# A change to a kernel

A Trainium2 kernel in raw Bass. Each change is traced through the code before it is run; then its result is given, and at the end why.

## The inputs

From the reference program:

~~~python
D_MODEL = 1024
BATCH = 1
SEQ = 256
DEPTH = 1
MIX_WIDTH = D_MODEL
MLSTM_WIDTH = MIX_WIDTH // 2
MLSTM_HEADS = 4
MLSTM_HEAD_DIM = MLSTM_WIDTH // MLSTM_HEADS
MLSTM_CHUNK = 128
MLSTM_M_INIT = -1e30
HYENA_WIDTH = MIX_WIDTH - MLSTM_WIDTH
HYENA_GROUPS = 4
HYENA_GROUP_DIM = HYENA_WIDTH // HYENA_GROUPS
HYENA_ORDER = 2
HYENA_DIRS = 2
HYENA_BANDS = 16
HYENA_EMB_DIM = 1 + 2 * HYENA_BANDS
HYENA_FILTER_HIDDEN = 64
HYENA_WINDOW_SHIFT = 0.05
HYENA_SLOW_DECAY = -math.log(1e-2) / 1.5
HYENA_FAST_DECAY = -math.log(1e-2) / 0.3
SHORT_CONV = 3
N_GATE_COLS = 4 * MLSTM_HEADS
PROJ_COLS = 4 * MLSTM_WIDTH + N_GATE_COLS + (HYENA_ORDER + 1) * HYENA_WIDTH
N_EXPERTS = 16
EC_CAPACITY_FACTOR = 2
EXPERT_FF = 2 * D_MODEL
RMS_EPS = 1e-6
DEPTH_2 = 2
CTX_LEN = 256
GRID_W = 64
HEAD_DIM = 64
NA_HEADS = 6
NA_WIN_ROWS = 8
NA_WIN_COLS = 16
GLA_HEADS = 4
GLA_DK = 32
GLA_DV = 64
GLA_RANK = 16
GLA_GATE_NORM = 16.0
GLA_CHUNK = 64
GQA_Q_HEADS = 6
GQA_KV_HEADS = 2
Q_BLOCK = 128
def setup_inputs(seed=0):
    out = dict(first_inputs(seed))
    for name, value in second_inputs(seed + 1).items():
        if name != "x":
            out[name + "_2"] = value
    return out
def setup_inputs(seed=0):
    import zlib
    import numpy as np
    out = dict(_drawn_inputs(seed))
    spreads = {}
    factors = {'g_mix': 4.938,
     'conv_qk_b': 23.071,
     'mlstm_norm_g': 8.0,
     'hy_freq': 3.54,
     'hyena_norm_g': 5.263,
     'g_ffn': 3.836,
     'g_final': 3.102,
     'ctx_2': 4.089,
     'b_ada_2': 5.517,
     'na_rpb_2': 64.0,
     'gla_wa2_2': 6.03,
     'gla_ba_2': 57.158,
     'gla_norm_w_2': 8.0,
     'gqa_qnorm_w_2': 8.0,
     'gqa_knorm_w_2': 8.0}
    for name, (base, spread) in spreads.items():
        noise = np.random.default_rng([zlib.crc32(name.encode()), seed]).standard_normal(out[name].shape)
        drawn = base * np.exp(spread * noise) if base else spread * noise
        out[name] = jnp.asarray(drawn.astype(out[name].dtype))
    for name, factor in factors.items():
        out[name] = (out[name] * factor).astype(out[name].dtype)
    return out
~~~

## The kernel

This version passes the check below. Parts that the changes do not touch are left out, as marked.

~~~python
from contextlib import ExitStack
import concourse.bass as bass
from concourse import mybir
import numpy as np
ALU = mybir.AluOpType
ACT = mybir.ActivationFunctionType
AX = mybir.AxisListType
F32 = mybir.dt.float32
P = 128
D = 1024
KD = D // P
T = 256
# ... lines 13 to 16 left out
NE = 16
# ... lines 18 to 24 left out
ALPHA = 4.0 ** 0.25
NB = 8
ALL_BANKS = tuple(range(NB))
# ... lines 28 to 31 left out
X, C = 0, 1
# ... lines 33 to 41 left out
    at, out = 0, {}
# ... lines 43 to 113 left out
def build(nc, I, out):
    ctx = ExitStack()
    with ctx:
        def sb(name, shape):
            return ctx.enter_context(nc.sbuf_tensor(name, shape, F32))
        def sem(name):
            return ctx.enter_context(nc.semaphore(name))
# ... lines 121 to 127 left out
        XC = sb("XC", [P, KD, 2 * T])
        xT = XC[:, :, 0:T]
        arena = sb("arena", [P, 28700])
        def at(start, *shape):
            n = int(np.prod(shape))
            v = arena[:, start:start + n]
            if len(shape) == 2:
                v = v.rearrange("p (a b) -> p a b", b=shape[1])
            if len(shape) == 3:
                v = v.rearrange("p (a b c) -> p a b c", b=shape[1], c=shape[2])
            return v
        def pc(name, j=0, n=1):
            a = pcol[name][0] + j
            return par[:, a:a + n]
        def tb(name):
            return tab[:, slice(*tcol[name])]
        ident, ones = tb("ident"), tb("ones")
# ... lines 145 to 151 left out
        def KS(o, which, n, k=1):
# ... lines 153 to 169 left out
        T1 = at(23600, 8 * T)
# ... lines 171 to 176 left out
        rs = at(27328, T)
# ... lines 178 to 196 left out
        htok = at(2048, TT, D)
# ... lines 198 to 204 left out
        ysb = at(26112, D)
# ... lines 206 to 212 left out
        wa2 = at(1408, 4, P).rearrange("p (l d) x -> p l d x", l=2)
        mod2 = mod2early
# ... lines 215 to 220 stand in the diff
        gav = at(5248, 6, P)
        mu, rs2 = at(6016, T), at(6272, T)
        sga = at(6016, 2, 2 * T)
        nak, gak, nav = at(12288, 3, 3 * T), at(14592, 2, 3 * T), at(16128, 6, 384)
        naq, gaq, glqk, glv = at(18432, 3, T), at(19200, 3, T), at(19968, 2, T), at(20480, 2, T)
# ... lines 226 to 228 left out
        HID = at(18432, 22, T)
        gsq = at(6016, 2, T)
        grt = at(6528, 2, T)
        khat, ktok = at(22272, 2, T), at(22784, 4, P)
        WW = at(24064, 42, 64)
# ... lines 234 to 240 stand in the diff
        og = [og_x, at(17920, 2, T)]
        AB2 = [at(9216, 2, T), at(21760, 2, T)]
# ... lines 243 to 249 left out
        PT = [[XC[:, 4 * e:4 * e + 4, T:2 * T] for e in range(2)], [U[:, 4 * e:4 * e + 4, :] for e in range(2)]]
# ... lines 251 to 255 left out
        ps = [ctx.enter_context(nc.psum_tensor(f"ps{b}", [P, 512], F32)) for b in range(NB)]
        full = [sem(f"full{b}") for b in range(NB)]
        free = [sem(f"free{b}") for b in range(NB)]
        place = {}
        turn_of, uses = {}, [0] * NB
        def open_bank(pe, name, banks=ALL_BANKS):
            assert name not in place, name
            n = turn_of[banks] = turn_of.get(banks, -1) + 1
            b = banks[n % len(banks)]
            use = uses[b]
            uses[b] += 1
            place[name] = (b, use)
            if use:
                pe.wait_ge(free[b], use)
            return ps[b]
        def close_bank(ins, name):
            ins.then_inc(full[place[name][0]], 1)
        def read_bank(eng, name):
            b, use = place[name]
            eng.wait_ge(full[b], use + 1)
            return ps[b]
        def chain(eng, own):
# ... lines 278 to 281 left out
            def step(ins, sem=None, frees=None):
                if frees is not None:
                    b, use = place[frees]
                    sem, value = free[b], use + 1
                else:
                    sem = sem or own
                    value = count(sem)
                ins.then_inc(sem, 1)
                eng.wait_ge(sem, value)
            def tell(sem):
                count(sem)
                eng.sem_inc(sem, 1)
# ... lines 294 to 298 left out
        landed = [sem(f"landed{i}") for i in range(LANES)]
# ... lines 300 to 321 stand in the diff
        sg_ready, hid_done, hdt_ready = sem("gate_silu_ready"), sem("hidden_done"), sem("hidden_by_feature")
# ... lines 323 to 332 left out
        (ab_ready, u_ready, lr_ready, zb_ready, abs_ready, log_ready, sums_ready, gsq_ready, gsqrt_ready,
         groot_ready, gnorm_ready, nm_ready, pe_ready, pn_ready, pt_ready, res_ready,
# ... lines 335 to 340 stand in the diff
            return w.rearrange("(k p) n -> p k n", p=P)[:, :, a:a + n]
# ... lines 342 to 346 left out
        stream = [(f"ada{j}", ada_slot(w_ada, j)) for j in range(5)]
        for j, (n, a) in enumerate((("q", 0), ("k", 512), ("v", 1024), ("o", 1536), ("x1", 2064), ("x2", 2576), ("z", 3088))):
            stream += [(n, cols(w_in, a, 512)), (f"ada{5 + j}", ada_slot(w_ada, 5 + j))]
        stream += [(f"ada0_{j}", ada_slot(I["w_ada_2"][0], j)) for j in range(12)]
        late = [(f"ada1_{j}", ada_slot(I["w_ada_2"][1], j)) for j in range(12)]
        stream += late[:6] + [(f"out{j}", cols(w_out, 512 * j, 512)) for j in range(2)] + late[6:]
        n_before = len(stream)
        GROUPS = NE // 4
        UNITS = 8
        def second(l, st):
# ... lines 357 to 359 left out
            part = {n: cols(wi, a, w) for n, a, w in
                    (("gl_g", 1664, 288), ("gl_lr", 1920, 32), ("gl_qkv", 1152, 512), ("gl_kv", 1280, 384), ("ga_q", 1952, 384),
                     ("ga_kv", 2336, 256), ("na_q", 0, 384), ("na_k", 384, 384), ("na_v", 768, 384))}
# ... lines 363 to 384 left out
        for stage, name in (("gla1", "gl_kv"), ("gqa_kv1", "ga_kv"), ("na_k1", "na_k"), ("na_v1", "na_v")):
# ... lines 386 to 388 left out
        for g in range(GROUPS):
# ... lines 390 to 393 left out
        for s, (kind, i) in enumerate(STEPS):
            if kind == "down":
                g = i // 8
                w = I["w_down"][0, 4 * g:4 * g + 4].rearrange("e (f p) n -> p f e n", p=P)
                stream += [(f"down{g}_{f}", w[:, f]) for f in (2 * (i % 8), 2 * (i % 8) + 1)]
            else:
                e = i // 2
                w = I["w_" + kind][0, e].rearrange("(k p) n -> p k n", p=P)
                stream += [(f"{kind}{e}_{h}", w[:, 2 * h:2 * h + 2, :]) for h in (2 * (i % 2), 2 * (i % 2) + 1)]
            if s in CTX_AT:
                stream += CTX_STAGES[CTX_AT[s]][1]
# ... lines 405 to 411 stand in the diff
            def run(s):
# ... lines 413 to 421 left out
        place_of, after = [], []
        top = 0
        for n, (name, src) in enumerate(stream):
# ... lines 425 to 451 left out
        def pe_second(pe, take, release, release_with):
# ... lines 453 to 459 left out
            def project(item, spec, banks, parts=1, st=None, turn=None, kt=KD):
                held = {}
                for h in range(parts):
                    w = take(item if parts == 1 else item[:-2] + "ab"[h] + item[-2:])
                    for name, regions in spec:
                        if h == 0:
                            held[name] = open_bank(pe, name, banks)
                        for r, (rows_, region) in enumerate(regions):
                            last = all(r2[1] <= rows_[0] or rows_[1] <= r2[0] for r2, _ in regions[r + 1:])
                            for kk in range(kt // parts):
                                k = h * (kt // parts) + kk
                                if turn is not None and name == spec[0][0] and r == 0:
                                    pe.wait_ge(u_ready[st], KD * turn + k + 1)
# ... lines 473 to 480 left out
            def whole(parts):
                for _ in parts:
                    assert False
# ... lines 484 to 525 left out
            def na_qk(name, N, banks, parts=1):
                spec = [(f"na_{name}0{N}", [features(0, 0), features(T, P)]), (f"na_{name}1{N}", [features(0, 2 * P)])]
                return project(f"na_{name}{N}", spec, banks, parts)
            def na_v(N, banks, parts=1):
# ... lines 530 to 595 left out
                b = open_bank(pe, "gls" + N, banks)
                close_bank(mm(b[:], tb2("half64"), gsq.rearrange("p c t -> p (c t)"), start=True, stop=True), "gls" + N)
# ... lines 598 to 604 stand in the diff
                N, bk = "c0", CTX_BANKS
                def parts(stage, work):
# ... lines 607 to 620 left out
                yield from parts("na_q", na_qk("q", N, bk, 2))
                yield "na_q"
                yield from parts("na_k", na_qk("k", N, bk, 2))
# ... lines 624 to 645 left out
                def turn(n):
# ... lines 647 to 680 left out
                def mean(r):
                    b = open_bank(pe, f"lm{r}{N}", bk)
                    for k in range(KD):
                        pe.wait_ge(res_ready[C], KD * r + k + 1)
                        m = mm(b[:, 0:T], ones, XC[:, k, T:2 * T], start=(k == 0), stop=(k == KD - 1))
                    close_bank(m, f"lm{r}{N}")
# ... lines 687 to 695 left out
                pe.wait_ge(hj_ready[C], 11)
                b = [open_bank(pe, f"fr{i}_{N}", bk) for i in range(4)]
                for j in range(11):
# ... lines 699 to 708 left out
                    else:
                        release_with(f"fr3_{N}")
                    yield f"fr{j}"
                mean(1)
                yield "mean1"
                variance(C, 1, 0, N, bk)
                yield "var1"
                N = "c1"
                whole(gates(C, 1, N, bk, 2))
# ... lines 718 to 724 left out
                yield from parts("na_k1", na_qk("k", N, bk, 2))
                head_roots(C, N, bk, 1, 3)
                yield "na_k1"
                keys_turned(1, N, bk)
                yield from parts("na_v1", na_v(N, bk, 2))
# ... lines 730 to 737 stand in the diff
                whole(gqa_q(N, bk))
                for n in range(3):
                    level(n, X, 1 + l, N, GLA_BANKS)
                whole(gqa_kv(N, bk))
                for n in range(3, 6):
# ... lines 743 to 749 stand in the diff
                head_roots(X, N, bk, 0, 2 * l + 1)
                head_roots(X, N, bk, 1, 2 * l + 2)
                gla_out(X, 1 + l, N, bk)
                whole(na_v(N, bk))
# ... lines 754 to 781 left out
                def turn(n):
# ... lines 783 to 798 left out
                for j in range(NU // 4):
                    if 4 * j + 4 < NU:
                        scores(j + 1)
                    turn(4 * j)
                    turn(4 * j + 1)
                    if j:
                        values(j - 1)
                    turn(4 * j + 2)
                    turn(4 * j + 3)
# ... lines 808 to 814 stand in the diff
                    if k == KD - 1:
                        close_bank(m, name)
                def tile(b, w, c, src, turn=None, kt=KD):
                    for k in range(kt):
                        if turn is not None:
                            pe.wait_ge(u_ready[X], KD * turn + k + 1)
                        m = mm(b, w[:, k, c:c + P], src[:, k, :], start=(k == 0), stop=(k == kt - 1))
                    return m
                for m_ in range(KD):
                    if m_ % 4 == 0:
                        w = take(f"wo{m_ // 4}{N}")
                    b = open_bank(pe, f"wo{m_}_{N}")
                    close_bank(tile(b[:, 0:T], w, P * (m_ % 4), oT[X]), f"wo{m_}_{N}")
                    if m_ % 4 == 3:
# ... lines 829 to 841 stand in the diff
                for m_ in range(KD):
                    w = take(f"fo{m_}{N}")
                    b = open_bank(pe, f"fo{m_}_{N}")
                    close_bank(tile(b[:, 0:T], w, 0, HID, kt=22), f"fo{m_}_{N}")
# ... lines 846 to 853 stand in the diff
        def _(pe):
            mm = nc.tensor.matmul
            taken = [0]
            def take(name):
                n = taken[0]
                assert stream[n][0] == name, (stream[n][0], name)
                taken[0] += 1
                pe.wait_ge(landed[n % LANES], landing[n])
                return slot(n, stream[n][1])
            def release(ins):
                ins.then_inc(drained, 1)
                freed.append((drained, 1 + sum(s is drained for s, _ in freed)))
            def release_with(name):
                b, use = place[name]
                freed.append((full[b], use + 1))
# ... lines 869 to 905 left out
            def sums(name, src, count):
                pe.wait_ge(sq_ready, count)
                b = open_bank(pe, name, MIX_BANKS)
                for k in range(KD):
                    m = mm(b[:, 0:T], ones, src[:, k, :], start=(k == 0), stop=(k == KD - 1))
                close_bank(m, name)
# ... lines 912 to 916 left out
            pe.wait_ge(hid_ready, 1)
# ... lines 918 to 920 left out
            pe.wait_ge(hid_ready, 2)
# ... lines 922 to 931 left out
            for o in range(2):
                pe.wait_ge(ks_ready, 2 * (o + 1))
# ... lines 934 to 946 left out
            T1v = T1.rearrange("p (a b) -> p a b", b=T)
# ... lines 948 to 980 left out
            for t in range(TT):
                for d in range(2):
                    o = b[:, 8 * t + 4 * d:8 * t + 4 * d + 4]
                    whole = (t == 1) == (d == 0)
# ... lines 985 to 1160 left out
            for s, (kind, i) in enumerate(STEPS):
# ... lines 1162 to 1177 left out
                    down(g, 2 * p, dn)
                    down(g, 2 * p + 1, dn)
# ... lines 1180 to 1186 stand in the diff
            def a(out_, in_, f, **kw):
                return nc.scalar.activation(out_, in_, f, **kw)
            def a_rows(name, j):
# ... lines 1190 to 1195 left out
                step(a(stages[name][:, j % 2, :], b[:], ACT.Copy), frees=f"row_{name}{j}")
# ... lines 1197 to 1199 left out
            for i in range(2):
# ... lines 1201 to 1203 left out
                step(a((hid, hid2)[i][0:64, :], hid2[0:64, :], ACT.Sin), hid_ready)
# ... lines 1205 to 1215 left out
            def root(name, out_, n, k):
                read_bank(act, name)
                step(a(out_, ps[place[name][0]][:, 0:n], ACT.Sqrt, scale=1.0 / D, bias=tb("eps")), frees=name)
                tell(root_ready)
# ... lines 1220 to 1230 left out
            act.wait_ge(g_ready, 1)
# ... lines 1232 to 1284 left out
        def act_moe(act, step, tell, ada2, context):
            a = nc.scalar.activation
            def root(name):
                b = read_bank(act, name)
                step(a(rs, b[:, 0:T], ACT.Sqrt, scale=1.0 / D, bias=tb("eps")), frees=name)
                tell(root_ready)
# ... lines 1291 to 1300 left out
            for k in range(KD):
                b = read_bank(act, f"xs{k}")
                step(a(xs[:, k, :], b[:], ACT.Copy), frees=f"xs{k}")
                tell(xs_ready)
            for g2 in range(2):
                b = read_bank(act, f"ct{g2}")
                step(a(CT[:, 2 * g2:2 * g2 + 2, :], b[:].rearrange("p (a b) -> p a b", a=2), ACT.Copy), frees=f"ct{g2}")
                tell(ct_ready)
            def silu(e):
                for u in range(2):
                    b = read_bank(act, f"gu{e}{u}")
                    step(a(hidm[u], b[:, 0:T], ACT.Silu), sg_ready)
            def by_feature(e):
                b = read_bank(act, f"hd{e}")
                step(a(hdT[:, e % 4].rearrange("p f s -> p (f s)"), b[:], ACT.Copy), frees=f"hd{e}")
# ... lines 1316 to 1318 left out
            for s, (kind, i) in enumerate(STEPS):
# ... lines 1320 to 1322 left out
                    silu(i // 2)
# ... lines 1324 to 1330 stand in the diff
            T1v = T1.rearrange("p (a b) -> p a b", b=T)
            if k != 1:
                step(tt(T1v, src, src, ALU.mult), sq_ready)
            if k == 3:
                read_bank(dve, "col_ada0_2")
            step(stt(out=A1, in0=scale, scalar=1.0, in1=gain, op0=ALU.add, op1=ALU.mult))
            dve.wait_ge(root_ready, k)
            step(v.reciprocal(rs, rs))
            for j in range(KD):
                step(stt(out=hT[:, j, :], in0=src[:, j, :], scalar=A1[:, j:j + 1], in1=rs, op0=ALU.mult, op1=ALU.mult))
                step(ts(hT[:, j, :], hT[:, j, :], shift[:, j:j + 1], None, ALU.add))
            tell(h_ready)
        def dve_mixers(dve, step, tell):
            v = nc.vector
            tt, ts, stt = v.tensor_tensor, v.tensor_scalar, v.scalar_tensor_tensor
            def turned(name, j):
                b = read_bank(dve, f"col_{name}{j}")
                if name == "ada":
                    step(tt(mod[:, 16 * j:16 * j + 16].rearrange("p (g i) -> p g i", i=4), b[:, 0:16].rearrange("p (i g) -> p g i", g=4),
                            pc("b_ada", 16 * j, 16).rearrange("p (g i) -> p g i", i=4), ALU.add), frees=f"col_{name}{j}")
# ... lines 1351 to 1362 left out
            for i in range(2):
                b = read_bank(dve, f"hid{i + 1}")
                if i:
                    ada1()
                    dve.wait_ge(hid_ready, 1)
# ... lines 1368 to 1404 left out
            T1v = T1.rearrange("p (a b) -> p a b", b=T)
# ... lines 1406 to 1434 left out
            dve.wait_ge(g_ln, 1)
# ... lines 1436 to 1557 left out
            dve.wait_ge(root_ready, 2)
# ... lines 1559 to 1571 left out
        def dve_moe(dve, step, tell, ada2, context):
            v = nc.vector
            tt, ts, stt = v.tensor_tensor, v.tensor_scalar, v.scalar_tensor_tensor
# ... lines 1575 to 1601 left out
            for t in range(TT):
                step(ts(sel[:, t].rearrange("p e s -> p (e s)"), which[:], tb("token")[:, t:t + 1], None, ALU.is_equal), frees="best0" if t else None)
            tell(sel_ready)
# ... lines 1605 to 1616 stand in the diff
            ctx_stage = stages_of(context())
            for s, (kind, i) in enumerate(STEPS):
# ... lines 1619 to 1625 left out
                elif kind == "gate" and g and i % UNITS < 4:
                    added(g - 1, i % UNITS)
                elif kind == "down" and i % 8 == 7:
                    for n in range(2):
                        b = read_bank(dve, f"dn{g}{n}")
# ... lines 1631 to 1641 stand in the diff
                step(stt(out=xT[:, j, :], in0=xT[:, j, :], scalar=pc("g_final", j), in1=rs, op0=ALU.mult, op1=ALU.mult), x3_ready)
        def act_second(act, step, tell):
            a = nc.scalar.activation
            def evac(name, dst, f=ACT.Copy, o=0, n=2 * T, width=P, frees=True, **kw):
# ... lines 1646 to 1650 left out
            def modulate(st, k):
                step(a(U[:, k, :], ctx_x[st][:, k, :], ACT.Identity, scale=A2[st][:, k:k + 1], bias=B2[st][:, k:k + 1]), u_ready[st])
            def gates(st, l, N):
                evac("gl_lr" + N, gllr[0:32, :], n=T, width=32)
                tell(lr_ready[st])
                if st == X or l == 0:
                    evac("gl_g" + N, glg, ACT.Silu)
            def gla(st, l, N):
                if st == X or l == 0:
                    evac("gl_qk" + N, glqk[:, 0, :], n=T, frees=False, scale=32 ** -0.5)
# ... lines 1661 to 1683 left out
            def head_roots(st, N, q):
                c, n = ((0, 3), (3, 2))[q]
                b = read_bank(act, f"gn{q}{N}")
                step(a(grow[st][0:64, c:c + n, :], b[0:64, 0:P * n].rearrange("p (c t) -> p c t", c=n), ACT.Sqrt,
                       scale=1 / 64, bias=tb("eps")[0:64]), frees=f"gn{q}{N}")
                tell(gsqrt_ready[st])
            def na_q(N):
                evac("na_q0" + N, naq[:, 0:2, :], scale=0.125)
                evac("na_q1" + N, naq[:, 2, :], n=T, scale=0.125)
            def na_k(st, l, N):
                evac("na_k0" + N, nak[:, 0:2, kslice(st, l)])
                evac("na_k1" + N, nak[:, 2, kslice(st, l)], n=T)
            def na_v(st, l, N):
# ... lines 1697 to 1699 left out
            def key_decays(l):
                act.wait_ge(sums_ready[C], l + 1)
                for d in range(2):
                    b = B[C + l][:, d, :]
                    step(a(khat[:, d, :], b, ACT.Exp, scale=-1.0, bias=b[:, T - 1:T] if d == 0 else b[:, 0:1]))
# ... lines 1705 to 1715 left out
            def gla_squares(st, run):
                act.wait_ge(og_ready, run + 1)
                step(a(gsq, og[st], ACT.Square), osq_ready)
            def gla_roots(st, N):
# ... lines 1720 to 1730 stand in the diff
            def remodulate(st, l, r):
                for k in range(KD):
                    act.wait_ge(xhat_ready[st], KD * (2 * l + r) + k + 1)
                    modulate(st, k)
            def context():
                N = "c0"
                act.wait_ge(ab_ready[C], 1)
# ... lines 1738 to 1783 left out
                def soft(n):
# ... lines 1785 to 1787 left out
                    for e in range(2):
                        step(a(Prc[:, n % 2, e, :], b[:, T * e:T * e + T], ACT.Exp, scale=1.0 if kind == "na" else 0.125,
                               bias=nmc[:, n % 2, e:e + 1], accum_out=smc[:, n % 2, e:e + 1]), frees=f"sc{n}{N}" if e else None)
# ... lines 1791 to 1809 left out
                for j in range(6):
                    yield f"fa{j}_a"
                    for i in range(2 if j < 5 else 1):
                        x = 2 * j + i
                        if x >= 2:
                            act.wait_ge(hj_ready[C], x - 1)
# ... lines 1816 to 1849 left out
            def latent(l):
# ... lines 1851 to 1867 left out
                for n in range(5, 8):
# ... lines 1869 to 1875 stand in the diff
                gla_roots(X, N)
                def soft(n):
# ... lines 1878 to 1880 left out
                    step(a(Pr[n % 8], b[:], ACT.Exp, scale=1.0 if kind == "na" else 0.125,
                           bias=nm[:, n % 8:n % 8 + 1], accum_out=sm[:, n % 8:n % 8 + 1]), frees=f"sc{n}{N}")
# ... lines 1883 to 1900 left out
                    turned(n + 3)
# ... lines 1902 to 1908 stand in the diff
                    tell(sga_ready[X])
                centred_squares(X, l, 1, N)
                norm_root(X, l, 1, N)
# ... lines 1912 to 1918 stand in the diff
            return context, first_modulation, latent
        def dve_second(dve, step, tell):
            v = nc.vector
            tt, ts, stt = v.tensor_tensor, v.tensor_scalar, v.scalar_tensor_tensor
            def enlarge(st):
                for k in range(KD):
                    dve.wait_ge(u_ready[st], k + 1)
                    x = ctx_x[st][:, k, :]
                    step(ts(x, x, ALPHA, None, ALU.mult))
            def gate_sums(st, l):
# ... lines 1929 to 1931 left out
                step(stt(out=AB2[st], in0=la[i], scalar=-1.0, in1=la[i], op0=ALU.mult, op1=ALU.max), abs_ready[st])
                dve.wait_ge(log_ready[st], l + 1)
                step(stt(out=la[i], in0=la[i], scalar=0.0, in1=AB2[st], op0=ALU.min, op1=ALU.subtract))
                step(ts(la[i], la[i], 1 / 16, None, ALU.mult))
# ... lines 1936 to 1945 left out
            def head_normed(st, l, N, q):
                ks = kslice(st, l)
# ... lines 1948 to 1985 left out
            def diagonal_blocks(st, run, N):
                for h in range(4):
# ... lines 1988 to 1992 left out
                    step(v.tensor_reduce(lr, lv.rearrange("p t (v x) -> p t x v", v=6), AX.X, ALU.add))
# ... lines 1994 to 2003 left out
            def gla_normed(st, run, l):
                dve.wait_ge(oroot_ready, run + 1)
                step(v.reciprocal(grt, grt))
                step(stt(out=og[st], in0=og[st], scalar=pc(f"gla_norm_{l}"), in1=grt, op0=ALU.mult, op1=ALU.mult))
                step(tt(oT[st][:, 3:5, :], og[st], glg, ALU.mult))
            def residual(st, l, name, m, o, gate, last):
                b = read_bank(dve, name)
                x = ctx_x[st][:, m, :]
# ... lines 2012 to 2029 stand in the diff
                step(v.reciprocal(rs2, rs2))
                for m in range(KD):
                    x = ctx_x[st][:, m, :]
                    step(stt(out=x, in0=x, scalar=pc(f"ln{r + 1}_g_{l}", m), in1=rs2, op0=ALU.mult, op1=ALU.mult), xhat_ready[st])
            def carried(st, l, r):
                n = 2 * l + r
                for m in range(KD):
                    x = ctx_x[st][:, m, :]
                    dve.wait_ge(u_ready[st], KD * (n + 1) + m + 1)
                    step(ts(x, x, ALPHA, AB_[st][:, m:m + 1], ALU.mult, ALU.add))
            def context():
                N = "c0"
                step(ts(A2[C], mod2[:, 0, 8:16, C], 1.0, None, ALU.add))
                step(v.tensor_copy(B2[C], mod2[:, 0, 0:8, C]), ab_ready[C])
# ... lines 2044 to 2120 left out
                for j in range(6):
                    for n in ("fa{}_a", "fa{}", "fb{}_a"):
                        yield n.format(j)
                    for i in range(2 if j < 5 else 1):
                        x = 2 * j + i
                        dve.wait_ge(sga_ready[C], x + 1)
# ... lines 2127 to 2154 left out
                state(1, N)
                yield "state1"
# ... lines 2157 to 2162 stand in the diff
                    level(n, X, 1 + l)
                dve.wait_ge(qe_exp, l + 1)
# ... lines 2165 to 2175 left out
                def largest(n):
# ... lines 2177 to 2180 left out
                    step(ts(m, m, -1.0 if kind == "na" else -0.125, None, ALU.mult), nm_ready[X])
# ... lines 2182 to 2185 left out
                def output(j):
                    kind, hp, _, _ = UNITS2[4 * j]
                    b = read_bank(dve, f"ov{j}{N}")
                    step(v.tensor_copy(oT[X][:, (0 if kind == "na" else 5) + hp, :], b[:, 0:T]), frees=f"ov{j}{N}")
                for j in range(NU // 4 + 1):
# ... lines 2191 to 2200 left out
                    if n < NU:
                        inverted(n + 2)
# ... lines 2203 to 2224 stand in the diff
                        x = xT[:, m, :]
                        step(ts(x, x, pc(f"ln2_b_{l}", m), None, ALU.add))
                    tell(out_ready)
            return context, latent
        def pool_mixers(pool, step, tell):
# ... lines 2230 to 2233 left out
            for m in range(12):
                pool.wait_ge(hx_evac, m // 4 + 1)
                x, y, tmp = hxc[:, m, :], hxp[:, m, :], at(12312, T)
                step(g.tensor_scalar(x, y[:, 0:T], pc("conv_hy_w", m), pc("conv_hy_b", m), ALU.mult, ALU.add))
                for j in (1, 2):
                    step(g.tensor_scalar(tmp, y[:, j:j + T], pc("conv_hy_w", 12 * j + m), None, ALU.mult))
                    step(g.tensor_tensor(x, x, tmp, ALU.add))
# ... lines 2241 to 2282 left out
        def _(sp):
# ... lines 2284 to 2289 left out
            sp.dma_start(xT, I["xT"].rearrange("(k p) t -> p k t", p=P)).then_inc(s_x, 16)
# ... lines 2291 to 2309 left out
            for n in range(n_before, len(stream)):
                if n == n_before + 4:
                    sp.wait_ge(xs_ready, 8)
                    sp.wait_ge(ct_ready, 2)
# ... lines 2314 to 2320 stand in the diff
                    else:
# ... lines 2322 to 2327 left out
            sp.dma_start(out.rearrange("(k p) t -> p k t", p=P), xT).then_inc(s_out, 16)
# ... lines 2329 to 2372 left out
~~~

## The check

Each version is built for the chip and then run in the instruction-level simulator with its race detector on. The run must end, and the outputs must be finite and agree with the reference within bounds. A version can fail by a data race, a semaphore race, a deadlock, NaN or inf, wrong values, a read of memory that it has not written, or a refusal by the build. The simulator fills memory that was never written with NaN and refuses most reads of bytes that still belong to an earlier tile. The race detector takes semaphore waits and drains, with what follows from them, as order. Queue order serves between TensorE's matmuls and transposes, except in the row-tile case below; on another engine it does not order a compute instruction's write after an earlier compute instruction's read, whatever the distance. It also counts as data races, when nothing orders them, two engines on one PSUM bank and 32-partition quadrant, reads included; two matmuls from different row tiles of one tiling mode into one bank and quadrant; and two Pool instructions in which different Q7 cores both read or both write the same 16 partitions, the cores being counted from each operand's start partition. A wait on an engine's compute instruction covers its earlier compute instructions. Most reads of SBUF or PSUM bytes last written under another tensor's name are refused, padding included.

## Change 1, to the kernel above

~~~diff
--- before.py
+++ after.py
@@ -215,6 +215,10 @@
         A2, B2, AB_ = ([at(1920 + 8 * (2 * i + s), 8) for s in range(2)] for i in range(3))
         nm, sm = at(1984, 8), at(1992, 8)
         nmc, smc = at(1976, 2, 2), at(1980, 2, 2)
+        RAW = T + 2
+        raw = at(9200, KD, RAW)
+        rawt = at(7152, 4, T)
+        GA, cc = at(2000, 8), at(2008, 4)
         ctx_x = [XC[:, :, 0:T], XC[:, :, T:2 * T]]
         U = at(2176, KD, T)
         S0 = [at(4224 + 512 * l, 2, T) for l in range(2)]
@@ -234,7 +238,7 @@
         def tabs(start, *shape):
             v = tab[:, start:start + int(np.prod(shape))]
             return v.rearrange("p (a b) -> p a b", b=shape[1]) if len(shape) == 2 else v
-        oT = [at(7168, KD, T), tabs(800, KD, T)]
+        oT = [at(7152, KD, T), tabs(800, KD, T)]
         la_x, B_x, og_x, qe = (tabs(800 + 512 * i, 2, T) for i in range(4))
         la = [la_x, at(16896, 2, T), at(18432, 2, T)]
         B = [B_x, at(17408, 2, T), at(18944, 2, T)]
@@ -300,22 +304,21 @@
         drained = sem("slots_drained")
         act_own, dve_own, pool_own = sem("act_step"), sem("dve_step"), sem("pool_step")
         pad_ready = sem("pads_ready")
-        hid_ready, hid2_ready = sem("hid_ready"), sem("hid2_ready")
+        hid_ready = sem("hid_ready")
         arg_ready = sem("sine_argument_ready")
         win_ready, win_used = sem("window_ready"), sem("window_used")
-        ks_ready, kspec_ready = sem("filters_ready"), sem("filter_spectra_ready")
+        ks_ready = sem("filters_ready")
         sq_ready, root_ready, h_ready = sem("squares_ready"), sem("roots_ready"), sem("h_ready")
         qk_evac, hx_evac, o_evac = sem("qk_evacuated"), sem("hx_evacuated"), sem("o_gate_ready")
         v_ready = sem("v_ready")
         conv_ready, qk_ready = sem("qk_convolved"), sem("qk_ready")
         z_ready, zt_ready, y_ready = sem("z_ready"), sem("z_by_token_ready"), sem("y_spectrum_ready")
-        g_ready, g_exp, g_ln = sem("gates_ready"), sem("gates_exp"), sem("gates_log")
+        g_ready, g_ln = sem("gates_ready"), sem("gates_log")
         lf_ready, diag_ready = sem("log_forget_ready"), sem("diagonals_ready")
         mx_ready, em_ready = sem("max_ready"), sem("exp_minus_max_ready")
         e_arg, e_ready, p_ready = sem("decay_argument"), sem("decay_ready"), sem("weights_ready")
         hs_ready, ss_ready, hn_ready = sem("h_summed"), sem("head_squares"), sem("h_normed")
         ym_ready, yh_ready = sem("y_mlstm_ready"), sem("y_hyena_ready")
-        x1_ready = sem("x_mixed")
         lg_max, lg_exp, aff_ready, best_ready = sem("logit_max"), sem("logit_exp"), sem("affinity_ready"), sem("best_by_expert")
         ht_ready, sel_ready = sem("h_by_token"), sem("selection_ready")
         xs_ready, ct_ready = sem("chosen_ready"), sem("combine_ready")
@@ -335,6 +338,8 @@
          mu_ready, cen_ready, csq_ready, lroot_ready, xhat_ready, sga_ready, hj_ready) = (
             [sem(n + "_x"), sem(n + "_ctx")] for n in names.split())
         ww_ready, sums_inverted = sem("bias_masked"), sem("softmax_sums_inverted")
+        raw_cols, raw_ready = sem("raw_columns_ready"), sem("raw_operand_ready")
+        raw_gate = sem("raw_gate_ready")
         qe_exp, qe_ready = sem("query_decay_exp"), sem("queries_decayed")
         x3_ready, row_ready, hc_ready = sem("x_first_block"), sem("modulation_row_ready"), sem("hyena_convolved")
         def cols(w, a, n):
@@ -405,7 +410,7 @@
         n_moe = len(stream)
         for l in range(2):
             part = second(l, X)
-            stream += part("gl_g", "gl_qkv", "ga_q", "ga_kv", "na_q", "na_k", "na_v", "wo0", "wo1")
+            stream += part("na_q", "gl_g", "gl_qkv", "ga_q", "ga_kv", "na_k", "na_v", "wo0", "wo1")
             stream += part(*[f"fi{j}" for j in range(11)], *[f"fo{m}" for m in range(KD)])
         def stages_of(engine):
             done = []
@@ -598,7 +603,7 @@
             def variance(st, r, l, N, banks):
                 b = open_bank(pe, f"lv{r}{N}", banks)
                 for k in range(KD):
-                    pe.wait_ge(csq_ready[st], KD * (2 * l + r) + k + 1)
+                    pe.wait_ge(csq_ready[st], KD * (2 * l + r + (st == X)) + k + 1)
                     m = mm(b[:, 0:T], ones, U[:, k, :], start=(k == 0), stop=(k == KD - 1))
                 close_bank(m, f"lv{r}{N}")
             def context():
@@ -730,8 +735,34 @@
                 yield "na_v1"
                 state(1, N, bk)
                 yield "state1"
+            def raw_tile(name, w, c, turn, ks=range(KD)):
+                b = ps[place[name][0]] if ks[0] else open_bank(pe, name)
+                for k in ks:
+                    pe.wait_ge(raw_ready, KD * turn + k + 1)
+                    m = mm(b[:, 0:RAW], w[:, k, c:c + P], raw[:, k, :], start=(k == 0), stop=(k == KD - 1))
+                if k == KD - 1:
+                    close_bank(m, name)
+            def raw_queries(l, mean=None):
+                w = take(f"na_qx{l}")
+                raw_tile(f"rq0x{l}", w, 0, 2 * l, range(4))
+                if mean:
+                    mean(1, KD - 1)
+                raw_tile(f"rq0x{l}", w, 0, 2 * l, range(4, KD))
+                if mean is None:
+                    b = open_bank(pe, "ssf")
+                    for k in range(KD):
+                        pe.wait_ge(csq_ready[X], k + 1)
+                        m = mm(b[:, 0:T], ones, T1[:, T * k:T * k + T], start=(k == 0), stop=(k == KD - 1))
+                    close_bank(m, "ssf")
+                raw_tile(f"rq1x{l}", w, P, 2 * l)
+                if mean:
+                    variance(X, 1, l - 1, f"x{l - 1}", ALL_BANKS)
+                raw_tile(f"rq2x{l}", w, 2 * P, 2 * l)
+                release_with(f"rq2x{l}")
             def latent(l):
                 N, bk = f"x{l}", MAIN_BANKS
+                if l == 0:
+                    raw_queries(0)
                 whole(gates(X, l, N, bk, 2 * l))
                 forget_gates(X, l, N, bk)
                 whole(gla(X, l, N, bk))
@@ -743,7 +774,6 @@
                     level(n, X, 1 + l, N, GLA_BANKS)
                 head_sums(X, N, bk, 0, 3 * l + 2)
                 head_sums(X, N, bk, 1, 3 * l + 3)
-                whole(na_qk("q", N, bk))
                 for n in range(6, 9):
                     level(n, X, 1 + l, N, GLA_BANKS)
                 whole(na_qk("k", N, bk))
@@ -808,7 +838,7 @@
                 values(NU // 4 - 1)
                 pe.wait_ge(o_ready, l + 2)
                 def mean(r, k):
-                    pe.wait_ge(res_ready[X], KD * (2 * l + r) + k + 1)
+                    pe.wait_ge(res_ready[X], KD * (2 * l + r + 1) + k + 1)
                     name = f"lm{r}{N}"
                     b = ps[place[name][0]] if k else open_bank(pe, name)
                     m = mm(b[:, 0:T], ones, xT[:, k, :], start=(k == 0), stop=(k == KD - 1))
@@ -829,13 +859,20 @@
                         release_with(f"wo{m_}_{N}")
                     if m_:
                         mean(0, m_ - 1)
+                w = take(f"fi0{N}")
+                raw_tile(f"ra0{N}", w, 0, 2 * l + 1, range(4))
                 mean(0, KD - 1)
+                raw_tile(f"ra0{N}", w, 0, 2 * l + 1, range(4, KD))
+                raw_tile(f"ra1{N}", w, P, 2 * l + 1)
                 variance(X, 0, l, N, ALL_BANKS)
-                for j in range(11):
+                raw_tile(f"rb0{N}", w, T, 2 * l + 1)
+                raw_tile(f"rb1{N}", w, T + P, 2 * l + 1)
+                release_with(f"rb1{N}")
+                for j in range(1, 11):
                     w = take(f"fi{j}{N}")
                     for x, kind in enumerate(("fa", "fb")):
                         b = open_bank(pe, f"{kind}{j}_{N}")
-                        tile(b[:, 0:T], w, T * x, U, 2 * l + 1 if j + x == 0 else None)
+                        tile(b[:, 0:T], w, T * x, U, 2 * l + 1 if j == 1 and x == 0 else None)
                         close_bank(tile(b[:, T:2 * T], w, T * x + P, U), f"{kind}{j}_{N}")
                     release_with(f"fb{j}_{N}")
                 pe.wait_ge(hj_ready[X], 11 * (l + 1))
@@ -846,8 +883,11 @@
                     release_with(f"fo{m_}_{N}")
                     if m_:
                         mean(1, m_ - 1)
-                mean(1, KD - 1)
-                variance(X, 1, l, N, ALL_BANKS)
+                if l == 0:
+                    raw_queries(1, mean)
+                else:
+                    mean(1, KD - 1)
+                    variance(X, 1, l, N, ALL_BANKS)
             return context, latent
         block = ctx.enter_context(nc.Block())
         @block.tensor
@@ -1180,7 +1220,6 @@
                 ctx_stage(s)
             for r in range(4):
                 combine(GROUPS - 1, r, ALL_BANKS)
-            sums("ssf", T1v, 3)
             for l in range(2):
                 latent(l)
         def act_mixers(act, step, tell):
@@ -1324,7 +1363,6 @@
                 elif kind == "down" and i % 8 == 0:
                     by_feature(i // 2 + 3)
                 ctx_stage(s)
-            root("ssf")
         def modulated(dve, step, tell, gain, scale, shift, k, src):
             v = nc.vector
             tt, ts, stt = v.tensor_tensor, v.tensor_scalar, v.scalar_tensor_tensor
@@ -1605,12 +1643,14 @@
             for t in range(TT):
                 step(tt(selg[:, t].rearrange("p e s -> p (e s)"), sel[:, t].rearrange("p e s -> p (e s)"), gate[:], ALU.mult), frees="best1" if t else None)
             tell(sel_ready)
-            def added(g, r):
+            def added(g, r, sem=None):
                 b = read_bank(dve, f"cb{g}{r}")
                 for x in range(2):
                     m = 2 * r + x
                     step(stt(out=xT[:, m, :], in0=b[:, T * x:T * x + T], scalar=mod[:, 40 + m:41 + m], in1=xT[:, m, :],
                              op0=ALU.mult, op1=ALU.add), frees=f"cb{g}{r}" if x else None)
+                    if sem:
+                        tell(sem)
             dve.wait_ge(s_x, 32)
             dve.wait_ge(xs_ready, 8)
             dve.wait_ge(ct_ready, 2)
@@ -1631,11 +1671,13 @@
                         step(v.tensor_copy(ysb[:, W * n:W * n + W], b[:]), frees=f"dn{g}{n}")
                         tell(y_evac)
                 ctx_stage(s)
+            step(ts(A2[X], mod2[:, 0, 8:16, X], 1.0, None, ALU.add))
+            step(v.tensor_copy(B2[X], mod2[:, 0, 0:8, X]))
+            step(tt(GA, A2[X], pc("g_final", 0, 8), ALU.mult))
+            step(v.memset(raw[:, :, T], 0.0))
+            step(v.tensor_copy(raw[:, :, T + 1], B2[X]), raw_cols)
             for r in range(4):
-                added(GROUPS - 1, r)
-            step(tt(T1.rearrange("p (a b) -> p a b", b=T), xT, xT, ALU.mult), sq_ready)
-            step(ts(A2[X], mod2[:, 0, 8:16, X], 1.0, None, ALU.add))
-            step(v.tensor_copy(B2[X], mod2[:, 0, 0:8, X]), ab_ready[X])
+                added(GROUPS - 1, r, res_ready[X])
             dve.wait_ge(root_ready, 4)
             step(v.reciprocal(rs, rs))
             for j in range(KD):
@@ -1720,11 +1762,19 @@
                 evac("gls" + N, grt, ACT.Sqrt, scale=1 / 64, bias=tb("eps"))
                 tell(oroot_ready)
             def centred_squares(st, l, r, N):
+                if st == X and 2 * l + r < 3:
+                    for m in range(KD):
+                        raw_operand(2 * l + r + 1, m)
                 evac(f"lm{r}{N}", mu, n=T, scale=1.0 / D)
                 tell(mu_ready[st])
                 for k in range(KD):
                     act.wait_ge(cen_ready[st], KD * (2 * l + r) + k + 1)
                     step(a(U[:, k, :], ctx_x[st][:, k, :], ACT.Square), csq_ready[st])
+            def raw_operand(turn, m):
+                act.wait_ge(res_ready[X], KD * turn + m + 1)
+                if m == 0:
+                    act.wait_ge(raw_cols, turn + 1)
+                step(a(raw[:, m, 0:T], xT[:, m, :], ACT.Copy, scale=GA[:, m:m + 1]), raw_ready)
             def norm_root(st, l, r, N):
                 evac(f"lv{r}{N}", rs2, ACT.Sqrt, n=T, scale=1.0 / D, bias=tb("ln_eps"))
                 tell(lroot_ready[st])
@@ -1869,7 +1919,6 @@
                     level(n, X, 1 + l)
                 for q in range(2):
                     head_roots(X, N, q)
-                na_q(N)
                 na_k(X, l, N)
                 gla_squares(X, 1 + l)
                 na_v(X, l, N)
@@ -1902,7 +1951,11 @@
                 centred_squares(X, l, 0, N)
                 norm_root(X, l, 0, N)
                 remodulate(X, l, 0)
-                for j in range(11):
+                for i in range(2):
+                    act.wait_ge(raw_gate, 2 * l + i + 1)
+                    step(a(rawt[:, i, :], rawt[:, i, :], ACT.Silu, bias=cc[:, i:i + 1]))
+                tell(sga_ready[X])
+                for j in range(1, 11):
                     if j >= 2:
                         act.wait_ge(hj_ready[X], 11 * l + j - 1)
                     evac(f"fa{j}_{N}", sga[:, j % 2, :], ACT.Silu)
@@ -1912,7 +1965,12 @@
                 if l == 0:
                     remodulate(X, l, 1)
             def first_modulation():
-                act.wait_ge(ab_ready[X], 1)
+                for m in range(KD):
+                    raw_operand(0, m)
+                    step(a(T1[:, T * m:T * m + T], xT[:, m, :], ACT.Square), csq_ready[X])
+                b = read_bank(act, "ssf")
+                step(a(rs, b[:, 0:T], ACT.Sqrt, scale=1.0 / D, bias=tb("eps")), frees="ssf")
+                tell(root_ready)
                 for k in range(KD):
                     act.wait_ge(x3_ready, k + 1)
                     modulate(X, k)
@@ -2012,18 +2070,50 @@
                 step(stt(out=x, in0=b[:, o:o + T], scalar=mod2[:, l, gate + m, st:st + 1], in1=x, op0=ALU.mult, op1=ALU.add),
                      frees=name if last else None)
                 tell(res_ready[st])
+            def ahead_of(st, l, r):
+                bias = pc(f"ln{r + 1}_b_{l}", 0, 8)
+                ahead, base = (l, 24) if r == 0 else (l + 1, 0)
+                step(ts(A2[st], mod2[:, ahead, base + 8:base + 16, st], 1.0, None, ALU.add))
+                step(tt(B2[st], A2[st], bias, ALU.mult))
+                step(tt(B2[st], B2[st], mod2[:, ahead, base:base + 8, st], ALU.add))
+                step(ts(AB_[st], bias, ALPHA, None, ALU.mult))
+            def raw_columns(l, r):
+                ahead_of(X, l, r)
+                step(tt(GA, A2[X], pc(f"ln{r + 1}_g_{l}", 0, 8), ALU.mult))
+                step(ts(raw[:, :, T], GA, -1.0, None, ALU.mult))
+                step(v.tensor_copy(raw[:, :, T + 1], B2[X]), raw_cols)
+            def raw_value(name, i, scale, shift=None):
+                b = read_bank(dve, name)
+                t = rawt[:, i, :]
+                if shift is None:
+                    step(tt(t, b[:, 0:T], scale, ALU.mult))
+                else:
+                    step(stt(out=t, in0=shift, scalar=b[:, T:T + 1], in1=b[:, 0:T], op0=ALU.mult, op1=ALU.add))
+                    step(tt(t, t, scale, ALU.mult))
+                return b, t
+            def raw_queries(l, scale, shift=None):
+                for i in range(3):
+                    b, t = raw_value(f"rq{i}x{l}", i, scale, shift)
+                    step(ts(naq[:, i, :], t, b[:, T + 1:T + 2], 0.125, ALU.add, ALU.mult), frees=f"rq{i}x{l}")
+            def raw_hidden(l, N):
+                for i in range(2):
+                    b, t = raw_value(f"ra{i}{N}", i, rs2, mu)
+                    step(v.tensor_copy(cc[:, i:i + 1], b[:, T + 1:T + 2]), frees=f"ra{i}{N}")
+                    tell(raw_gate)
+                for i in range(2):
+                    b, t = raw_value(f"rb{i}{N}", 2 + i, rs2, mu)
+                    if i == 0:
+                        dve.wait_ge(sga_ready[X], 11 * l + 1)
+                    step(stt(out=HID[:, i, :], in0=t, scalar=b[:, T + 1:T + 2], in1=rawt[:, i, :], op0=ALU.add, op1=ALU.mult),
+                         frees=f"rb{i}{N}")
+                tell(hj_ready[X])
             def centre(st, l, r):
                 dve.wait_ge(mu_ready[st], 2 * l + r + 1)
                 for m in range(KD):
                     x = ctx_x[st][:, m, :]
                     step(tt(x, x, mu, ALU.subtract), cen_ready[st])
-                if 2 * l + r < 3:
-                    bias = pc(f"ln{r + 1}_b_{l}", 0, 8)
-                    ahead, base = (l, 24) if r == 0 else (l + 1, 0)
-                    step(ts(A2[st], mod2[:, ahead, base + 8:base + 16, st], 1.0, None, ALU.add))
-                    step(tt(B2[st], A2[st], bias, ALU.mult))
-                    step(tt(B2[st], B2[st], mod2[:, ahead, base:base + 8, st], ALU.add))
-                    step(ts(AB_[st], bias, ALPHA, None, ALU.mult))
+                if st == C:
+                    ahead_of(st, l, r)
             def normed(st, l, r):
                 n = 2 * l + r
                 dve.wait_ge(lroot_ready[st], n + 1)
@@ -2157,6 +2247,7 @@
             def latent(l):
                 N = f"x{l}"
                 if l == 0:
+                    raw_queries(0, rs)
                     enlarge(X)
                 gate_sums(X, l)
                 for n in range(3):
@@ -2203,22 +2294,27 @@
                         inverted(n + 3)
                 output(NU // 4 - 1)
                 tell(o_ready)
+                raw_columns(l, 0)
                 for m in range(KD):
                     residual(X, l, f"wo{m}_{N}", m, 0, 16, True)
                 centre(X, l, 0)
                 normed(X, l, 0)
+                raw_hidden(l, N)
                 carried(X, l, 0)
-                for j in range(11):
+                for j in range(1, 11):
                     dve.wait_ge(sga_ready[X], 11 * l + j + 1)
                     b = read_bank(dve, f"fb{j}_{N}")
                     step(tt(HID[:, 2 * j:2 * j + 2, :], sga[:, j % 2, :].rearrange("p (i t) -> p i t", i=2),
                             b[:].rearrange("p (i t) -> p i t", i=2), ALU.mult), frees=f"fb{j}_{N}")
                     tell(hj_ready[X])
+                if l == 0:
+                    raw_columns(l, 1)
                 for m in range(KD):
                     residual(X, l, f"fo{m}_{N}", m, 0, 40, True)
                 centre(X, l, 1)
                 normed(X, l, 1)
                 if l == 0:
+                    raw_queries(1, rs2, mu)
                     carried(X, l, 1)
                 else:
                     for m in range(KD):
@@ -2314,7 +2410,7 @@
                     sp.dma_start(arena[:, 0:n_tab2], I["tables2"]).then_inc(s_tab2, 16)
                     sp.dma_start(wa2[0:32], I["gla_wa2"]).then_inc(s_tab2, 16)
                     sp.dma_start(tab[:, 2 * P:2 * P + n_tab3], I["tables3"]).then_inc(s_tab2, 16)
-                if stream[n][0] in ("na_qx0", "gl_gx1"):
+                if stream[n][0] in ("ga_kvx0", "na_qx1"):
                     l = int(stream[n][0][-1])
                     if l == 0:
                         sp.wait_ge(x3_ready, KD)
~~~

### Trace

1. The hunks, in order.
 - Buffers: `raw` at 9200, [8,258]; `rawt` at 7152, [4,256]; `GA`, `cc` at 2000 and 2008. `oT[X]` moves 7168→7152.
 - Semaphores: some unused names drop; `raw_cols`, `raw_ready`, `raw_gate` are added.
 - Stream: `na_q` goes first in each layer.
 - TensorE: `variance` offset by 8 for X; `raw_tile`, `raw_queries`; the `na_q` projection goes; `mean` offset; `fi0` goes through `raw`; `ssf` moves.
 - ScalarE: `root("ssf")` moves to `first_modulation`; `raw_operand`; SiLU in place on `rawt`.
 - VectorE: `added` signals `res_ready[X]`; `ahead_of`, `raw_columns`, `raw_value`, `raw_queries`, `raw_hidden`.
 - SP: wait anchors become `ga_kvx0` and `na_qx1`.

2. Extents. `raw` spans 9200 to 9200+8·258=11264. `oT[X]` spans 7152–9200, so it abuts `raw`; `rawt` is 7152–8176, inside `oT[X]`. `AB2[X]` is 9216–9728, inside `raw`. `GA` is 2000–2008 and `cc` 2008–2012, above `sm` (1992–2000) and below `htok` (2048). The owners of 7040–7152 and 9728–12288 are on left-out lines.

3. Does `AB2[X]` damage a live `raw`? `gate_sums(X, 0)` runs on VectorE after `raw_queries(0, rs)`, whose `read_bank` waits for full `rq2x0`, after the last TensorE read of turn 0. At l=1 `raw_queries(1, rs2, mu)` likewise precedes `gate_sums`. Columns 256 and 257 overwritten between turns are rewritten by `raw_columns`, and columns 0..255 by `raw_operand`. Closed.

4. Does `rawt` damage `oT[X]`? Its write follows full `ra0`, issued by TensorE after all `wo` matmuls; the Trainium skill's TensorE page says matmuls complete in program order. Turn 0 and turn 2 precede any `oT[X]` write of their layer. Closed.

5. Counts of `res_ready[X]`: `added` gives 1..8, `wo` of l=0 9..16, `fo` 17..24, `wo` of l=1 25..32, `fo` 33..40. `mean(r,k)` waits 8(2l+r+1)+k+1: 9 first, 24 at l=0,r=1,k=7, 40 last. `raw_operand` turns 0,1,2,3 wait 8·turn+m+1, which matches. `raw_cols` becomes 1 in MoE, then 2 (0,0), 3 (0,1), 4 (1,0), against waits turn+1. `csq_ready[X]` gains 8 squares first; `variance` adds 8. `raw_ready` reaches 32, turns 2l and 2l+1. All agree.

6. Hidden counts. `raw_gate` gives 2l+1 and 2l+2. `sga_ready[X]` gets one from the in-place SiLU and ten from j=1..10; VectorE waits 11l+1, then 11l+j+1. `hj_ready[X]` is 1+10=11 per layer, meeting TensorE's 11(l+1).

7. `sga[:,0]` is 6016–6528, which is `mu` plus `rs2`. Does ScalarE overwrite them while `raw_hidden` still reads? j=1 writes `sga[:,1]`, 6528–7040. j=2 waits `hj_ready` 11l+1, told after the last `rb1` step. The old j=0 write to `sga[:,0]` is gone, which is what makes this safe.

8. At l=1 `gsq` (6016) could be written while `raw_queries(1)` reads `mu` and `rs2`. TensorE's order puts `forget_gates` and `gla` before `gqa_q`, and the log step needs `abs_ready` from `gate_sums`, later on VectorE. ScalarE's own order of these lines is left out, so this rests on the matching TensorE order.

9. `naq` is 18432–19200, under `HID`, `la[2]` and `B[2]`. At l=1 the write follows full `rq0x1`, after every `fo` matmul. At l=0 the context's TensorE and ScalarE reads precede the `rq` matmuls, directly or through `raw_ready`. TensorE's score reads come after `level` results built on VectorE work later than `naq`. Nothing is left open.

10. Bank rotation around the FFN entry: wo0, wo1, lm0, wo2..wo7, ra0, ra1, lv0, rb0, rb1, fa1. `ra1` reuses `lm0`'s bank, eight on. `mean(0, KD - 1)` closes `lm0` before `ra1` opens, and ScalarE frees it after its eight `raw_operand` steps, which need only residuals and `raw_cols`. `rq1x1` against `lm1x0` is the same shape. `fb2` needs `ra0`, freed by `raw_hidden` before `carried`. The split `raw_tile` opens once (`ks[0]` is 0) and closes only at k=7. No cycle.

11. SP: `ga_kvx0` waits `x3_ready` 8, which needs `ssf`, which follows `rq0x0`, which needs only `na_qx0`, issued earlier. With the old anchor `na_qx0` now first, SP would have blocked its own supplier; the anchor moved. `WW` (24064) under `T1` (23600–25648) stays protected by `x3_ready`. Releases follow take order: `na_q`, then the gates; wo1, fi0, fi1.

12. Early writes in MoE. `raw` columns are set before `added`, and `T1` and `raw` rows while combines 1..3 may still read `ysb` and the combine matrix. `ysb` is 26112–27136, clear of both. `CT`'s address is left out; the region 11264–12288 just past `raw` has room for its 1024 words, but no printed line proves it. `dn` of the last group being read places all expert matmuls before.

13. WAR on `A2`, `B2`, `AB_`, `GA`: `raw_columns(0,0)` follows `enlarge`'s `u_ready` 8; (0,1) and (1,0) follow `carried`'s waits to 16 and 24. `GA` reads of turn 0 precede `root_ready` 4, later ones `mu_ready`. `centre` subtracts only after `mu_ready`, behind ScalarE's `raw_operand` reads and the mean matmuls. The dropped `ab_ready[X]` wait is covered by `x3_ready`.

14. Arithmetic. Column T holds −A2·g, so `mu·b[T]+b` is W·(GA(x−mu)); times `rs2`, plus column T+1 = W·B2, equals the projection of the modulated input. At turn 0 column T is zero and GA=A2·g_final with `rs`. The 0.125 stays; `fi0` offsets 0, 128, 256, 384 match the old tiles and HID rows 0 and 1.

15. Operands: each VectorE step has at most one PSUM tensor; `b[:, T:T+1]` is a pointer scalar, which the Trainium skill's PSUM page does not count. 258 columns fit a bank.

16. No fault is established. The riskiest access is `mu`/`rs2` under `sga`, closed by `act.wait_ge(hj_ready[X], 11 * l + j - 1)`; the residue is the unseen arena owners near 7040–7152 and `CT`. The forecast is a pass.

Verdict before the run: it passes the check (chance of passing: 82 in 100).

### Result

The version passed the check.

## Why change 1 passed

A near version failed with a data race:

~~~text
RaceCondition: Single-core race (core 0)
WRITE(arena) without proper synchronization with prior op READ(arena) which is DVE instruction #847, but this WRITE is only synchronized with DVE instructions through #846.
[cut]
~~~

From that version to this one:

~~~diff
--- before.py
+++ after.py
@@ -1954,5 +1954,5 @@
                 for i in range(2):
                     act.wait_ge(raw_gate, 2 * l + i + 1)
-                    step(a(sga[:, 0, T * i:T * i + T], rawt[:, i, :], ACT.Silu, bias=cc[:, i:i + 1]))
+                    step(a(rawt[:, i, :], rawt[:, i, :], ACT.Silu, bias=cc[:, i:i + 1]))
                 tell(sga_ready[X])
                 for j in range(1, 11):
@@ -2105,5 +2105,5 @@
                     if i == 0:
                         dve.wait_ge(sga_ready[X], 11 * l + 1)
-                    step(stt(out=HID[:, i, :], in0=t, scalar=b[:, T + 1:T + 2], in1=sga[:, 0, T * i:T * i + T], op0=ALU.add, op1=ALU.mult),
+                    step(stt(out=HID[:, i, :], in0=t, scalar=b[:, T + 1:T + 2], in1=rawt[:, i, :], op0=ALU.add, op1=ALU.mult),
                          frees=f"rb{i}{N}")
                 tell(hj_ready[X])
~~~

The riskiest place is the overlap `sga = at(6016, 2, 2 * T)` with `mu, rs2 = at(6016, T), at(6272, T)`: `sga[:, 0]` covers 6016–6528, which is both of them. `raw_hidden` reads `mu` and `rs2` four times, for `ra0`, `ra1`, `rb0` and `rb1`, and tells `raw_gate` after the first two.

The near version let ScalarE write `sga[:, 0, T * i:T * i + T]` after `act.wait_ge(raw_gate, 2 * l + i + 1)`. At i=0 that orders the write of `mu` only after the `ra0` work. VectorE goes straight on to `ra1`, whose `stt` has `in0=shift`, that is `mu`. The message fits: a write of the arena against DVE #847, ordered only through #846. Likely #847 is that `ra1` read; the message names only the arena, not `mu`. `rb1` would also have read overwritten statistics (not run).

The passing version writes `rawt[:, i, :]` in place. After each tell VectorE touches only other slices of `rawt` until `dve.wait_ge(sga_ready[X], 11 * l + 1)`. The next write to `sga[:, 0]` is j=2, behind `hj_ready` at 11l+1, told after the last `rb1` step.

The deciding rule is that a wait orders only the instructions up to the one that signals. The message shows it.

The trace in hindsight. The forecast was right. Step 7 decided it: it found `mu` and `rs2` under `sga[:, 0]`, recounted j=2's wait as 11l+1, and saw that no earlier write to that slot remains. It did not spell out that the in-place `rawt` slices are disjoint from VectorE's next ones; step 6 gives the counts that order them.



Steps 8, 9 and 12 rested partly on left-out lines: ScalarE's order at the second layer, the context's last reads, and the address of `CT`. Step 2 left the owners of 7040–7152 and 9728–12288 open. The simulator pass settles all of these for the checker, not for the chip.

To carry over. When a change makes a second engine start between two steps of a loop, list every operand the first engine still reads in later trips, and check that the slot now written does not alias any of them, at the exact semaphore value waited for.
